# A change to a kernel

A Trainium2 kernel in Tile. Each change is traced through the code before it is run; then its result is given, and at the end why.

## The inputs

From the reference program:

~~~python
D_MODEL = 1024
BATCH = 1
SEQ = 512
DEPTH = 2
N_RET_HEADS = 4
RET_HEAD_DIM = 128
RET_WIDTH = N_RET_HEADS * RET_HEAD_DIM
POOL_WINDOWS = (2, 4, 8, 16)
POOL_GROUP_DIM = 128
POOL_WIDTH = len(POOL_WINDOWS) * POOL_GROUP_DIM
MIX_WIDTH = RET_WIDTH + POOL_WIDTH
IN_WIDTH = 4 * RET_WIDTH + POOL_WIDTH
CHUNK = 128
ROPE_BASE = 10000.0
CONV_WIDTH = 31
D_FF = -(-8 * D_MODEL // (3 * 256)) * 256
EPS = 1e-6
N_EVEN = (DEPTH + 1) // 2
N_ODD = DEPTH // 2
kernel_name = "retention_pool_conformer_hybrid"
_drawn_inputs = setup_inputs
def setup_inputs(seed: int = 0) -> dict:
    key = jax.random.key(seed)
    ks = jax.random.split(key, 24)
    f32 = jnp.float32
    def dense(k, shape, fan_in):
        return jax.random.normal(k, shape, f32) * (fan_in ** -0.5)
    def gain(k, shape):
        return 1.0 + 0.05 * jax.random.normal(k, shape, f32)
    def bias(k, shape):
        return 0.01 * jax.random.normal(k, shape, f32)
    return {
        "x": jax.random.normal(ks[0], (BATCH, SEQ, D_MODEL), f32),
        "positions": jnp.broadcast_to(jnp.arange(SEQ, dtype=jnp.int32), (BATCH, SEQ)),
        "mixer_norm_g": gain(ks[1], (DEPTH, D_MODEL)),
        "ffn_norm_g": gain(ks[2], (DEPTH, D_MODEL)),
        "final_norm_g": gain(ks[3], (D_MODEL,)),
        "ret_w_in": dense(ks[4], (N_EVEN, D_MODEL, IN_WIDTH), D_MODEL),
        "ret_norm_g": gain(ks[5], (N_EVEN, RET_WIDTH)),
        "pool_w": dense(ks[6], (N_EVEN, len(POOL_WINDOWS), POOL_GROUP_DIM, POOL_GROUP_DIM), POOL_GROUP_DIM),
        "pool_scale": gain(ks[7], (N_EVEN, POOL_WIDTH)),
        "mix_w_out": dense(ks[8], (N_EVEN, MIX_WIDTH, D_MODEL), MIX_WIDTH),
        "conv_w_pw1": dense(ks[9], (N_ODD, D_MODEL, 2 * D_MODEL), D_MODEL),
        "conv_b_pw1": bias(ks[10], (N_ODD, 2 * D_MODEL)),
        "conv_w_dw": dense(ks[11], (N_ODD, CONV_WIDTH, D_MODEL), CONV_WIDTH),
        "conv_b_dw": bias(ks[12], (N_ODD, D_MODEL)),
        "conv_ln_g": gain(ks[13], (N_ODD, D_MODEL)),
        "conv_ln_b": bias(ks[14], (N_ODD, D_MODEL)),
        "conv_w_pw2": dense(ks[15], (N_ODD, D_MODEL, D_MODEL), D_MODEL),
        "conv_b_pw2": bias(ks[16], (N_ODD, D_MODEL)),
        "ffn_w_gate": dense(ks[17], (DEPTH, D_MODEL, D_FF), D_MODEL),
        "ffn_w_up": dense(ks[18], (DEPTH, D_MODEL, D_FF), D_MODEL),
        "ffn_w_down": dense(ks[19], (DEPTH, D_FF, D_MODEL), D_FF),
    }
def setup_inputs(seed=0):
    import zlib
    import numpy as np
    out = dict(_drawn_inputs(seed))
    spreads = {}
    factors = {'ret_norm_g': 2.747,
     'conv_b_pw1': 8.0,
     'conv_b_dw': 6.593,
     'conv_ln_b': 22.095,
     'conv_b_pw2': 8.0,
     'pool_scale': 2.719,
     'conv_ln_g': 3.551}
    for name, (base, spread) in spreads.items():
        noise = np.random.default_rng([zlib.crc32(name.encode()), seed]).standard_normal(out[name].shape)
        drawn = base * np.exp(spread * noise) if base else spread * noise
        out[name] = __import__('jax').numpy.asarray(drawn.astype(out[name].dtype))
    for name, factor in factors.items():
        out[name] = (out[name] * factor).astype(out[name].dtype)
    return out
~~~

## The kernel

This version passes the check below. Parts that the changes do not touch are left out, as marked.

~~~python
from contextlib import ExitStack
import numpy as np
import concourse.bass as bass
import concourse.tile as tile
from concourse import mybir
from concourse._compat import with_exitstack
F32 = mybir.dt.float32
F32R = mybir.dt.float32r
I32 = mybir.dt.int32
AF = mybir.ActivationFunctionType
ALU = mybir.AluOpType
PSUM = bass.MemoryType.PSUM
P = 128
D = 1024
S = 512
KT = D // P
NT = S // P
H = 4
DFF = 2816
FT = DFF // P
FH = FT // 2
CW = 31
EPS = 1e-6
CHUNK = 2048
AHEAD = 1
WARM = 10
FULL = slice(0, S)
NDVE = 2
HALVES = (slice(0, S // 2), slice(S // 2, S))
_VEC = {}
# ... lines 31 to 35 left out
NVEC = _at
_CON = {}
# ... lines 38 to 41 left out
NCON = _at
TWO_PI = 6.283185307179586476925286766559
S1 = 2048.0
MAGIC = 12582912.0
# ... lines 46 to 51 left out
    for _ in range(n):
# ... lines 53 to 65 left out
def trunk(ctx: ExitStack, tc: tile.TileContext, a: dict):
    nc = tc.nc
    const = ctx.enter_context(tc.tile_pool(name="const", bufs=1))
    res = ctx.enter_context(tc.tile_pool(name="res", bufs=1))
    wp = ctx.enter_context(tc.tile_pool(name="wp", bufs=AHEAD + 1))
    xp = ctx.enter_context(tc.tile_pool(name="xp", bufs=1))
    wk = ctx.enter_context(tc.tile_pool(name="wk", bufs=2))
    sm = ctx.enter_context(tc.tile_pool(name="sm", bufs=2))
    pmm = ctx.enter_context(tc.tile_pool(name="pmm", bufs=3, space=PSUM))
    paux = ctx.enter_context(tc.tile_pool(name="paux", bufs=2, space=PSUM))
    vec = const.tile([P, NVEC], F32, name="vec")
    con = const.tile([P, NCON], F32, name="con")
    vg = const.tile([P, KT], F32, name="vg")
    def V(name, i=0, n=1):
        o, _ = _VEC[name]
        return vec[:, o + i:o + i + n]
    def C(name, i=0, n=None):
        o, w = _CON[name]
        return con[:, o + i:o + i + (w if n is None else n)]
    warm = sm.tile([P, 1], F32, tag="warm", name="warm", bufs=1)
# ... lines 86 to 89 left out
    ones = C("ones")
    zero = wk.tile([P, S], mybir.dt.bfloat16, tag="act", name="zero")
    nc.vector.memset(zero, 0.0)
    idle = paux.tile([P, S], F32, tag="aux", name="ps_idle")
    for _ in range(WARM):
# ... lines 95 to 103 left out
        for half in range(2):
# ... lines 105 to 109 left out
    def start_load():
        i = state["started"]
        if i >= len(plan):
            return
        state["started"] += 1
        name, j, kt, c = plan[i]
        raw = wp.tile([P, CHUNK], F32, tag="wr", name=f"wr{i}", bufs=AHEAD + 1)
        if i == 0:
            for k in range(KT):
                s = slice(k * c, (k + 1) * c)
                nc.sync.dma_start(X[:, k, :], xT[k])
                nc.sync.dma_start(raw[:, s], a[name][j][:, s])
            nc.sync.dma_start(con, a["con"])
        else:
            pieces = 4 if i == 1 else 1
            step = kt * c // pieces
            for k in range(pieces):
                s = slice(k * step, (k + 1) * step)
                nc.sync.dma_start(raw[:, s], a[name][j][:, s])
        raws[i] = raw
    def split_load(pieces=1):
        i = state["next"]
        if i >= len(plan):
            return
        if i not in raws:
            start_load()
        state["next"] += 1
        name, j, kt, c = plan[i]
        n = kt * c
        raw = raws.pop(i)
        wh = wp.tile([P, CHUNK], F32R, tag="wh", name=f"wh{i}")
        wl = wp.tile([P, CHUNK], F32R, tag="wl", name=f"wl{i}")
        ready[(name, j)] = (wh[:, :n].rearrange("p (k c) -> p k c", c=c),
                            wl[:, :n].rearrange("p (k c) -> p k c", c=c))
        pieces = KT if i == 0 else 4 if i == 1 else pieces
        step = n // pieces
        for k in range(pieces):
            s = slice(k * step, (k + 1) * step)
            nc.scalar.copy(wh[:, s], raw[:, s])
            nc.vector.tensor_tensor(wl[:, s], raw[:, s], wh[:, s].bitcast(F32), ALU.subtract)
            if i == 0:
                norm_input(k, vg[:, k:k + 1], None, xin)
            yield
    def chunk(name, j, ahead=AHEAD):
        i = state["used"]
        assert plan[i][:2] == (name, j), (plan[i], name, j)
        state["used"] += 1
        while state["next"] <= min(i + ahead, len(plan) - 1):
            for _ in split_load():
                pass
        return ready.pop((name, j))
    def mm3(out, wh, wl, xh, xl, start, stop):
        nc.tensor.matmul(out, lhsT=wh, rhs=xh, start=start, stop=False)
        nc.tensor.matmul(out, lhsT=wh, rhs=xl, start=False, stop=False)
        nc.tensor.matmul(out, lhsT=wl, rhs=xh, start=False, stop=stop)
    def feature_major(ps, wh, wl, xh, xl, cols=FULL, between={}):
        for k in range(KT):
            if k in between:
                between[k]()
            for i in range(2):
                c = slice(i * P, (i + 1) * P)
                mm3(ps[:, i, cols], wh[:, k, c], wl[:, k, c], xh[k][:, cols], xl[k][:, cols], k == 0, k == KT - 1)
    def split_scaled(h, l, src, scale):
        nc.scalar.activation(h, src, AF.Identity, scale=scale)
        nc.vector.scalar_tensor_tensor(l, src, scale, h.bitcast(F32), ALU.mult, ALU.subtract)
    def split(h, l, src):
        nc.scalar.copy(h, src)
        nc.vector.tensor_tensor(l, src, h.bitcast(F32), ALU.subtract)
    X = res.tile([P, KT, S], F32, name="X")
    xT = a["xT"].rearrange("(k p) s -> k p s", p=P)
    xin = None
    xgh = [None] * KT
    xgl = [None] * KT
    def norm_input(k, gain, acc, pool=None):
        pool = pool or xp
        xgh[k] = pool.tile([P, S], F32R, tag=f"xgh{k}", name=f"xgh{k}")
        xgl[k] = pool.tile([P, S], F32R, tag=f"xgl{k}", name=f"xgl{k}")
        split_scaled(xgh[k], xgl[k], X[:, k, :], gain)
        if acc is not None:
            square(k, acc)
    def square(k, acc):
        if k == 0:
            nc.scalar.activation(acc, X[:, 0, :], AF.Square)
        else:
            sq = wk.tile([P, S], F32, tag="sq", name=f"sq{k}")
            nc.scalar.activation(sq, X[:, k, :], AF.Square)
            nc.vector.tensor_tensor(acc, acc, sq, ALU.add)
    def rsqrt(v, n, tag):
        y = sm.tile([P, n], F32, tag=f"rs_y{tag}", name="rs_y")
        t = sm.tile([P, n], F32, tag=f"rs_t{tag}", name="rs_t")
        hv = sm.tile([P, n], F32, tag=f"rs_h{tag}", name="rs_h")
        half = sm.tile([P, n], I32, tag=f"rs_i{tag}", name="rs_i")
        nc.vector.tensor_single_scalar(half, v.bitcast(I32), 1, ALU.logical_shift_right)
        nc.vector.tensor_scalar(y.bitcast(I32), half, -1.0, float(0x5F3759DF), ALU.mult, ALU.add)
        nc.vector.tensor_scalar_mul(hv, v, -0.5)
        for _ in range(3):
            nc.vector.tensor_tensor(t, y, y, ALU.mult)
            nc.vector.tensor_tensor(t, t, hv, ALU.mult)
            nc.vector.scalar_tensor_tensor(y, t, 1.5, y, ALU.add, ALU.mult)
        return y
    def token_sums(acc, cols=FULL):
        ps = paux.tile([P, S], F32, tag="aux", name="ps_ms")
        n = (cols.stop - cols.start) // P
        for t in range(n):
            at = cols.start + t * P
            nc.tensor.matmul(ps[:, t:t + 1], lhsT=acc[:, at:at + P], rhs=ones, start=True, stop=True)
        return ps[:, :n]
    def spread(v, name, out=None):
        n = v.shape[1]
        ps = paux.tile([P, S], F32, tag="aux", name=f"ps_{name}")
        for t in range(n):
            nc.tensor.matmul(ps[:, t * P:(t + 1) * P], lhsT=v[:, t:t + 1].to_broadcast([P, P]),
                             rhs=ident, start=True, stop=True)
        if out is None:
            out = wk.tile([P, n * P], F32, tag=f"bc_{name}", name=f"bc_{name}", bufs=1)
        nc.scalar.copy(out, ps[:, :n * P])
        return out
    def inv_rms(acc, cols=FULL, out=None):
        ps = token_sums(acc, cols)
        n = ps.shape[1]
        v = sm.tile([P, n], F32, tag=f"ms{n}", name="ms")
        nc.vector.tensor_scalar(v, ps, 1.0 / D, EPS, ALU.mult, ALU.add)
        r = rsqrt(v, n, f"a{n}")
        return r, spread(r, "rms", out)
    def new_acc():
        return wk.tile([P, S], F32, tag="acc", name="acc", bufs=1)
    def pair(name):
        return pmm.tile([P, 2, S], F32, tag="mm", name=name)
    def add_residual(j, ps, gain=None, acc=None, bias=None):
        xx = X[:, 2 * j:2 * j + 2, :]
        if bias is None:
            nc.vector.tensor_tensor(xx, ps, xx, ALU.add)
        else:
            for i in range(2):
                nc.vector.scalar_tensor_tensor(X[:, 2 * j + i, :], ps[:, i, :], bias(2 * j + i),
                                               X[:, 2 * j + i, :], ALU.add, ALU.add)
        if acc is not None:
            for i in range(2):
# ... lines 248 to 250 left out
                else:
                    square(k, acc)
    def both(ap):
        return ap.unsqueeze(1).to_broadcast([P, 2, S])
    def mixer():
        nonlocal xin
        with ExitStack() as m:
            mx = m.enter_context(tc.tile_pool(name="mx", bufs=1, reuse_waits="tile"))
            xin = mx
            acc = new_acc()
            wh0, wl0 = chunk("w_qk", 0)
            HP, HS = P // 2, S // 2
            posi = mx.tile([P, HS], I32, tag="u", name="posi")
            for i in range(2):
                nc.sync.dma_start(posi[i * HP:(i + 1) * HP], a["pos"][i * HS:(i + 1) * HS].partition_broadcast(HP))
            nc.sync.dma_start(vec, a["vec"])
            qk = [xp.tile([P, S], F32, tag=f"xgh{i}", name=f"qk{i}") for i in range(8)]
            pss = [pair("ps_qk0")]
            feature_major(pss[0], wh0, wl0, xgh, xgl)
            for k in range(KT):
                square(k, acc)
            rtok, rb = inv_rms(acc)
            ang = mx.tile([P, HS], F32, tag="win", name="ang", bufs=2)
            kq = mx.tile([P, HS], F32, tag="win", name="kq", bufs=2)
            cosr = mx.tile([P, S], F32, name="cosr")
            sinr = mx.tile([P, S], F32, name="sinr")
            nc.vector.tensor_copy(ang, posi)
            nc.vector.tensor_scalar_mul(ang, ang, C("invf"))
            for scale, bits, n in ((S1, 5, 10), (1.0, 12, 4)):
                nc.vector.tensor_scalar(kq, ang, 1.0 / (TWO_PI * scale), MAGIC, ALU.mult, ALU.add)
                nc.vector.tensor_scalar_sub(kq, kq, MAGIC)
                for c in _parts(bits, n):
                    nc.vector.scalar_tensor_tensor(ang, kq, -c * scale, ang, ALU.mult, ALU.add)
            nc.vector.tensor_scalar(ang, ang, 3.1415925, -3.1415925, ALU.min, ALU.max)
            nc.scalar.activation(kq, ang, AF.Abs)
            nc.vector.tensor_scalar(kq, kq, -1.0, TWO_PI / 4, ALU.mult, ALU.add)
            for src in range(2):
                ps_, ts_ = slice(src * HP, (src + 1) * HP), slice(src * HS, (src + 1) * HS)
                for dst in range(2):
                    pd = slice(dst * HP, (dst + 1) * HP)
                    nc.scalar.activation(cosr[pd, ts_], kq[ps_], AF.Sin)
                    nc.scalar.activation(sinr[pd, ts_], ang[ps_], AF.Sin, scale=1.0 - 2.0 * dst)
            nc.vector.tensor_tensor(cosr, cosr, rb, ALU.mult)
            nc.vector.tensor_tensor(sinr, sinr, rb, ALU.mult)
            for j in range(4):
                if j:
                    pss.append(pair(f"ps_qk{j}"))
                    feature_major(pss[j], *chunk("w_qk", j), xgh, xgl)
                for i in range(2):
                    q = qk[2 * j + i]
                    b = wk.tile([P, S], F32, tag="act", name="rot")
                    nc.vector.tensor_tensor(q, pss[j][:, i, :], cosr, ALU.mult)
                    nc.vector.tensor_tensor(b[:HP], pss[j][HP:, i, :], sinr[HP:], ALU.mult)
                    nc.vector.tensor_tensor(b[HP:], pss[j][:HP, i, :], sinr[:HP], ALU.mult)
                    nc.vector.tensor_tensor(q, q, b, ALU.add)
            dec = mx.tile([P, H, S], F32, name="dec")
            nc.sync.dma_start(dec, a["dec"].rearrange("h p s -> p h s"))
            pw = wk.tile([P, 4, P], F32, tag="gu", name="pw")
            pwh = mx.tile([P, 4, P], F32R, name="pwh")
            pwl = mx.tile([P, 4, P], F32R, name="pwl")
            nc.sync.dma_start(pw, a["pool_w"].rearrange("g c d -> c g d"))
            split(pwh, pwl, pw)
            mh = [None] * KT
            ml = [None] * KT
            for g in range(4):
                mh[4 + g] = mx.tile([P, S], F32R, name=f"mh{4 + g}")
                ml[4 + g] = mx.tile([P, S], F32R, name=f"ml{4 + g}")
            def pool_group(gi, ps):
                w = (2, 4, 8, 16)[gi]
                u = mx.tile([P, 16 + S], F32, tag="u", name="u")
# ... lines 321 to 323 left out
                while d < w:
                    nxt = mx.tile([P, 16 + S], F32, tag="win", name="win", bufs=2)
# ... lines 326 to 328 left out
                y = wk.tile([P, S], F32, tag="act", name="y")
# ... lines 330 to 332 left out
                yh = mx.tile([P, S], F32R, tag="yh", name="yh")
                yl = mx.tile([P, S], F32R, tag="yl", name="yl")
                split(yh, yl, y)
                po = paux.tile([P, S], F32, tag="aux", name=f"ps_p{gi}")
# ... lines 337 to 361 left out
            v = [xp.tile([P, S], F32, tag=f"xgl{t}", name=f"v{t}") for t in range(NT)]
            token_major("v", lambda t, ps: nc.vector.tensor_scalar_mul(v[t], ps, rtok[:, t:t + 1]))
            pos_ = [pair(f"ps_o{i}") for i in range(2)]
            for h in range(H):
                sT = []
                for j in range(NT):
                    n = S - j * P
                    ps = paux.tile([P, S], F32, tag="aux", name=f"ps_s{h}{j}")
                    nc.tensor.matmul(ps[:, :n], lhsT=qk[4 + h][:, j * P:(j + 1) * P], rhs=qk[h][:, j * P:],
                                     start=True, stop=True)
                    s = mx.tile([P, n], F32, tag=f"sT{j}", name=f"sT{h}{j}", bufs=2)
# ... lines 373 to 379 left out
            ret = [xp.tile([P, S], F32, tag=f"xgl{t}", name=f"ret{t}") for t in range(NT)]
            st = sm.tile([P, NT * H, 6], F32, name="st", bufs=1)
            ag = sm.tile([P, NT * H, 2], F32, name="ag", bufs=1)
# ... lines 383 to 391 left out
            var = sm.tile([P, NT * H], F32, name="var", bufs=1)
# ... lines 393 to 398 left out
            def gate(t, ps):
                sg = xp.tile([P, S], F32, tag=f"xgl{4 + t}", name=f"sg{t}")
                nc.scalar.activation(sg, ps, AF.Silu, scale=rtok[:, t:t + 1])
                nc.vector.tensor_tensor(ret[t], ret[t], sg, ALU.mult)
            token_major("g", gate)
            acc = new_acc()
            for j2 in range(2):
                ws = [chunk("w_o", 2 * j2 + jj) for jj in range(2)]
                pss = [pair(f"ps_wo{2 * j2 + jj}") for jj in range(2)]
                for ks in ((4, 5, 6, 7), (0, 1, 2, 3)):
                    for jj in range(2):
                        wh, wl = ws[jj]
                        for k in ks:
                            if mh[k] is None:
                                pt = paux.tile([P, S], F32, tag="aux", name=f"ps_t{k}")
                                for t in range(NT):
                                    nc.tensor.transpose(pt[:, t * P:(t + 1) * P], ret[t][:, k * P:(k + 1) * P], ident)
                                mh[k] = mx.tile([P, S], F32R, tag=f"xgh{k}", name=f"mh{k}")
                                ml[k] = mx.tile([P, S], F32R, tag=f"xgl{k}", name=f"ml{k}")
                                split_scaled(mh[k], ml[k], pt, V("ret_g", k))
                            for i in range(2):
                                mm3(pss[jj][:, i, :], wh[:, k, i * P:(i + 1) * P], wl[:, k, i * P:(i + 1) * P],
                                    mh[k], ml[k], k == 4, k == 3)
                for jj in range(2):
                    add_residual(2 * j2 + jj, pss[jj], lambda k: V("ffn_g", k), acc)
            return acc
    def ffn(layer, acc, gain):
        with tc.tile_pool(name=f"hp{layer}", bufs=FH + 2, reuse_waits="tile") as hp:
            return ffn_in(layer, acc, gain, hp)
    def ffn_in(layer, acc, gain, hp):
        nacc = rb = None
        for half in range(2):
            hh, hl = [], []
            for f in range(FH):
                wh, wl = chunk(f"w_gu{layer}", half * FH + f)
                ps = pair(f"ps_gu{f}")
                feature_major(ps, wh, wl, xgh, xgl)
                if rb is None:
                    _, rb = inv_rms(acc)
                t = wk.tile([P, 2, S], F32, tag="gu", name="gu")
                s = wk.tile([P, S], F32, tag="act", name="act")
                nc.vector.tensor_tensor(t, ps, both(rb), ALU.mult)
                nc.scalar.activation(s, t[:, 0, :], AF.Silu)
                nc.vector.tensor_tensor(s, s, t[:, 1, :], ALU.mult)
                hh.append(hp.tile([P, S], F32R, tag="hh", name=f"hh{f}"))
                hl.append(hp.tile([P, S], F32R, tag="hl", name=f"hl{f}"))
                split(hh[f], hl[f], s)
            if half:
                nacc = new_acc()
            for j in range(3 if gain is None and half else 4):
                ps = pair(f"ps_dn{j}")
                for i in range(2):
                    down(ps, i, *chunk(f"w_dn{layer}", half * 8 + 2 * j + i), hh, hl)
                add_residual(j, ps, gain, nacc)
        if gain is None:
            finish(hh, hl, nacc)
        return nacc
    def down(ps, i, wh, wl, hh, hl, cols=FULL, between={}):
        for f in range(FH):
            if f in between:
                between[f]()
            mm3(ps[:, i, cols], wh[:, f, :], wl[:, f, :], hh[f][:, cols], hl[f][:, cols], f == 0, f == FH - 1)
    def finish(hh, hl, acc):
        A, B = HALVES
        for k in range(6):
            nc.scalar.activation(X[:, k, :], X[:, k, :], AF.Identity, scale=V("fin_g", k))
        ps = pair("ps_dn3")
        pts, stats = {}, {}
        def tail_add(i, cols):
            x = X[:, 6 + i, cols]
            nc.vector.tensor_tensor(x, ps[:, i, cols], x, ALU.add)
            sq = wk.tile([P, S // 2], F32, tag="sq", name="sqf")
            nc.scalar.activation(sq, x, AF.Square)
            nc.vector.tensor_scalar_mul(x, x, V("fin_g", 6 + i))
            return sq
        def turn(t, ks):
            if t not in pts:
                pts[t] = pair(f"ps_x{t}")
            for k in ks:
                nc.tensor.transpose(pts[t][:, k // 4, k % 4 * P:(k % 4 + 1) * P], X[:, k, t * P:(t + 1) * P], ident)
        def sums(cols, sqs):
            ps_ = stats[cols.start] = paux.tile([P, S], F32, tag="aux", name="ps_fs")
            for t in range(2):
                for n, src in enumerate([acc[:, cols]] + sqs):
                    nc.tensor.matmul(ps_[:, t:t + 1], lhsT=src[:, t * P:(t + 1) * P], rhs=ones,
                                     start=n == 0, stop=n == len(sqs))
        def scale_rows(cols):
            v = sm.tile([P, 2], F32, tag="ms2", name="ms")
            nc.vector.tensor_scalar(v, stats[cols.start][:, :2], 1.0 / D, EPS, ALU.mult, ALU.add)
            r = rsqrt(v, 2, "a2")
            for t in range(2):
                at = cols.start // P + t
                o = [wk.tile([P, S], F32, tag=g, name="o") for g in ("gu", "act")]
                nc.scalar.mul(o[0], pts[at][:, 0, :], r[:, t:t + 1])
                nc.vector.tensor_scalar_mul(o[1], pts[at][:, 1, :], r[:, t:t + 1])
                for i, q in enumerate((nc.scalar, nc.sync)):
                    q.dma_start(a["out"][at * P:(at + 1) * P, i * S:(i + 1) * S], o[i])
        w6 = chunk("w_dn1", 14)
        w7 = chunk("w_dn1", 15)
# ... lines 498 to 501 left out
        def at3():
            sums(A, [s6, s7])
            turn(0, range(8))
        def at6():
            turn(1, range(8))
# ... lines 507 to 515 left out
    def conv(acc):
        with ExitStack() as m:
            cx = m.enter_context(tc.tile_pool(name="cx", bufs=1, reuse_waits="tile"))
            cw = m.enter_context(tc.tile_pool(name="cw", bufs=2, reuse_waits="tile"))
            W = CW + S
            HS = S // 2
            rb = None
            d = cx.tile([P, KT, S], F32, name="d")
            zl = cx.tile([P, KT, S], F32R, name="zl")
            zh = cx.tile([P, KT, S], F32R, name="zh")
            dsum = new_acc()
            mus = cx.tile([P, S], F32, name="mus")
            lrs = cx.tile([P, S], F32, name="lrs")
            us, Rs, dgs = {}, {}, {}
            def gated(j, ps, cols):
                n = cols.stop - cols.start
                if j not in us:
                    us[j] = cw.tile([P, W], F32, tag="uv" if j < NDVE else "u", name=f"u{j}")
                    nc.vector.memset(us[j][:, :CW], 0.0)
                t = wk.tile([P, 2, n], F32, tag="gu", name="gu")
                s = wk.tile([P, n], F32, tag="act", name="act")
                nc.vector.tensor_tensor(t, ps[:, :, cols], rb[:, cols].unsqueeze(1).to_broadcast([P, 2, n]), ALU.mult)
                nc.scalar.activation(s, t[:, 1, :], AF.Sigmoid, bias=V("b_pw1", 8 + j))
                nc.vector.scalar_tensor_tensor(us[j][:, CW + cols.start:CW + cols.stop], t[:, 0, :], V("b_pw1", j), s,
                                               ALU.add, ALU.mult)
                if j < NDVE:
                    return
                if j not in Rs:
                    Rs[j] = cw.tile([P, 4, 28 + S], F32, tag="R", name=f"R{j}")
                    dgs[j] = cw.tile([P, 4, 8, 32], F32, tag="dg", name=f"dg{j}")
                    nc.gpsimd.tensor_tensor(
                        dgs[j].rearrange("p i g c -> p (i g) c"),
                        V("dw", 32 * j, 32).unsqueeze(2).to_broadcast([P, 32, 32]),
                        C("mask32").unsqueeze(1).to_broadcast([P, 32, 32]), ALU.mult)
                lo, hi = cols.start + 28 if cols.start else 0, cols.stop + 28
                for q in range(4):
                    nc.sync.dma_start(Rs[j][32 * q:32 * q + 32, :, lo:hi],
                                      us[j][:, q + lo:q + hi])
            def conv_tile(j, cols, between={}):
                if j < NDVE:
                    o = d[:, j, cols]
                    for q in range(CW):
                        at = slice(1 + q + cols.start, 1 + q + cols.stop)
                        if q == 0:
                            nc.vector.tensor_scalar(o, us[j][:, at], V("dwc", CW * j), V("b_dw", j), ALU.mult, ALU.add)
                        else:
                            nc.vector.scalar_tensor_tensor(o, us[j][:, at], V("dwc", CW * j + q), o, ALU.mult, ALU.add)
                else:
                    ps = paux.tile([P, S], F32, tag="aux", name=f"ps_c{j}")
                    n = cols.stop - cols.start
                    for g in range(8):
                        if g in between:
                            between[g]()
                        for i in range(4):
                            nc.tensor.matmul(ps[32 * i:32 * i + 32, :n], lhsT=dgs[j][:, i, g, :],
                                             rhs=Rs[j][:, i, 4 * g + cols.start:4 * g + cols.stop],
                                             start=g == 0, stop=g == 7, skip_group_check=True)
                    return ps[:, :n]
            def product(j, ps, w, cols, between={}):
                nonlocal rb
                feature_major(ps, *w, xgh, xgl, cols, between)
                if rb is None:
                    _, rb = inv_rms(acc)
            NP = KT - 3
            s1 = dsum
            s2 = cx.tile([P, S], F32, name="s2")
            piv = mus
            def bias_tile(j, ps):
                nc.scalar.activation(d[:, j, :], ps, AF.Identity, bias=V("b_dw", j))
            def first_sums(j):
                if j == 0:
                    nc.vector.tensor_copy(dsum, d[:, 0, :])
                else:
                    nc.vector.tensor_tensor(dsum, dsum, d[:, j, :], ALU.add)
            def second_sums(j, cols):
                sq = s2 if j == 0 else wk.tile([P, cols.stop - cols.start], F32, tag="sq", name="sqc")
                nc.scalar.activation(sq, d[:, j, cols], AF.Square)
                if j:
                    nc.vector.tensor_tensor(s2[:, cols], s2[:, cols], sq, ALU.add)
            def pivot_tile(j, ps, cols):
                dj = d[:, j, cols]
                nc.vector.scalar_tensor_tensor(dj, ps, V("b_dw", j), piv[:, cols], ALU.add, ALU.subtract)
                nc.vector.tensor_tensor(s1[:, cols], s1[:, cols], dj, ALU.add)
                second_sums(j, cols)
            def two(ap):
                return ap.unsqueeze(1).to_broadcast([P, 2, HS])
            def stats(cols):
                p1, p2 = token_sums(s1, cols), token_sums(s2, cols)
                mean = sm.tile([P, 2], F32, tag="lm", name="mean", bufs=1)
                var = sm.tile([P, 2], F32, tag="lv", name="var", bufs=1)
                t = sm.tile([P, 2], F32, tag="lt", name="msq", bufs=1)
                nc.vector.tensor_scalar_mul(mean, p1, 1.0 / D)
                nc.vector.tensor_scalar(var, p2, 1.0 / D, EPS, ALU.mult, ALU.add)
                nc.vector.tensor_tensor(t, mean, mean, ALU.mult)
                nc.vector.tensor_tensor(var, var, t, ALU.subtract)
                return mean, rsqrt(var, 2, "a2")
            def centre(cols):
                for j in range(0, KT, 2):
                    dj = d[:, j:j + 2, cols]
                    nc.vector.tensor_tensor(dj, dj, two(mus[:, cols]), ALU.subtract)
            def swish(cols, between={}):
                for j in range(0, KT, 2):
                    if j in between:
                        between[j]()
                    dj = d[:, j:j + 2, cols]
                    nc.vector.tensor_tensor(dj, dj, two(lrs[:, cols]), ALU.mult)
                    for i in (j, j + 1):
                        nc.scalar.activation(d[:, i, cols], d[:, i, cols], AF.Silu, scale=V("ln_g", i), bias=V("ln_b", i))
                    if j:
                        split_z(j - 2, cols)
                split_z(KT - 2, cols)
            def split_z(j, cols):
                dj = d[:, j:j + 2, cols]
                nc.vector.tensor_copy(zh[:, j:j + 2, cols], dj)
                nc.vector.tensor_tensor(zl[:, j:j + 2, cols], dj, zh[:, j:j + 2, cols].bitcast(F32), ALU.subtract)
            for j in range(KT - 2):
                ps = pair(f"ps_pw{j}")
                product(j, ps, chunk("w_pw1", j), FULL)
                gated(j, ps, FULL)
                if j > NDVE:
                    bias_tile(j - 1, conv_tile(j - 1, FULL))
            for j in range(NDVE):
                conv_tile(j, FULL)
            for j in range(NP):
                first_sums(j)
            A, B = HALVES
            zhs = [zh[:, k, :] for k in range(KT)]
            zls = [zl[:, k, :] for k in range(KT)]
            row = {}
            def pivot():
                v = sm.tile([P, NT], F32, tag="lp", name="piv", bufs=1)
                nc.vector.tensor_scalar_mul(v, token_sums(dsum), 1.0 / (NP * P))
                row["piv"] = v
            def note(name, f, *args):
                row[name] = f(*args)
            with tc.manual_schedule(engines={mybir.EngineType.PE, mybir.EngineType.DVE, mybir.EngineType.Activation,
                                             mybir.EngineType.SP}):
                p6, p7 = [pair(f"ps_pw{j}") for j in (6, 7)]
                w6 = chunk("w_pw1", 6)
                start_load()
                product(6, p6, w6, A, {4: pivot, 7: lambda: spread(row["piv"], "mu", piv)})
                gated(6, p6, A)
                nc.vector.scalar_tensor_tensor(s1, piv, -float(NP), dsum, ALU.mult, ALU.add)
                for j in range(NP):
                    nc.vector.tensor_tensor(d[:, j, :], d[:, j, :], piv, ALU.subtract)
                    second_sums(j, FULL)
                c5 = conv_tile(5, FULL)
                w7 = chunk("w_pw1", 7, 0)
                product(7, p7, w7, A)
                start_load()
                pivot_tile(5, c5, FULL)
                gated(7, p7, A)
                product(6, p6, w6, B)
                c6 = conv_tile(6, A)
                gated(6, p6, B)
                for _ in split_load():
                    pass
                pivot_tile(6, c6, A)
                product(7, p7, w7, B)
                gated(7, p7, B)
                warm = sm.tile([P, 1], F32, tag="warm", name="warm2", bufs=1)
                nc.scalar.activation(warm, ones, AF.Silu)
                load = split_load(2)
                next(load)
                pivot_tile(7, conv_tile(7, A), A)
                c6 = conv_tile(6, B, {4: lambda: note("A", stats, A)})
                pivot_tile(6, c6, B)
                c7 = conv_tile(7, B, {0: lambda: spread(row["A"][0], "mu", mus[:, A]),
                                      2: lambda: spread(row["A"][1], "lrs", lrs[:, A])})
                centre(A)
                swish(A, {4: lambda: pivot_tile(7, c7, B)})
                w0 = chunk("w_pw2", 0, 0)
                w1 = chunk("w_pw2", 1, 0)
                q0, q1 = [pair(f"ps_p2{j}") for j in range(2)]
                feature_major(q0, *w0, zhs, zls, A, {4: lambda: note("B", stats, B),
                                                     7: lambda: spread(row["B"][0], "mu", mus[:, B])})
                next(load)
                centre(B)
                feature_major(q1, *w1, zhs, zls, A, {3: lambda: spread(row["B"][1], "lrs", lrs[:, B])})
                swish(B)
                feature_major(q0, *w0, zhs, zls, B)
                feature_major(q1, *w1, zhs, zls, B)
            nacc = new_acc()
            for j in range(4):
                ps = (q0, q1)[j] if j < 2 else pair(f"ps_p2{j}")
                if j >= 2:
                    feature_major(ps, *chunk("w_pw2", j), zhs, zls)
                add_residual(j, ps, lambda k: V("ffn_g", 8 + k), nacc, bias=lambda k: V("b_pw2", k))
            return nacc
    acc = mixer()
    acc = ffn(0, acc, lambda k: V("mix_g", 8 + k))
    acc = conv(acc)
    acc = ffn(1, acc, None)
def _chunks(w, cols, kt=None):
    K, M = w.shape
    kt = K // P if kt is None else kt
    n = K // (kt * P)
    a = w.reshape(n, kt, P, M // cols, cols).transpose(0, 3, 2, 1, 4)
    return np.ascontiguousarray(a).reshape(n * (M // cols), P, kt * cols)
def _paired(a, b):
    K, M = a.shape
    return np.stack([a.reshape(K, M // P, P), b.reshape(K, M // P, P)], 2).reshape(K, 2 * M)
def _cols(v):
    return np.asarray(v).reshape(-1, P).T
def _constants():
# ... lines 721 to 726 left out
    half = P // 2
    inv = f(10000.0) ** (-np.arange(half, dtype=f) / f(half))
    con[:, _CON["invf"][0]] = np.tile(inv.astype(f), 2)
# ... lines 730 to 737 left out
def kernel(**inputs):
# ... lines 739 to 767 left out
    for name, v in ins.items():
        v = np.ascontiguousarray(v)
        arrays[f"in_{name}"] = v
        args[name] = nc.dram_tensor(f"in_{name}", v.shape, mybir.dt.from_np(v.dtype), kind="ExternalInput").ap()
    args["out"] = nc.dram_tensor("out_0", (S, D), F32, kind="ExternalOutput").ap()
# ... lines 773 to 777 left out
~~~

## The check

Each version is built for the chip and then run in the instruction-level simulator with its race detector on. The run must end, and the outputs must be finite and agree with the reference within bounds. A version can fail by a data race, a semaphore race, a deadlock, NaN or inf, wrong values, a read of memory that it has not written, or a refusal by the build. The simulator fills memory that was never written with NaN and refuses most reads of bytes that still belong to an earlier tile. Tile gives a tile its slot at its first write; tiles of one tag take their slots in the order in which the code first writes them, while other ready work may be reordered; a deadlock over slots is found when the kernel is built. The race detector takes semaphore waits and drains, with what follows from them, as order. Queue order serves between TensorE's matmuls and transposes, except in the row-tile case below; on another engine it does not order a compute instruction's write after an earlier compute instruction's read, whatever the distance. It also counts as data races, when nothing orders them, two engines on one PSUM bank and 32-partition quadrant, reads included; two matmuls from different row tiles of one tiling mode into one bank and quadrant; and two Pool instructions in which different Q7 cores both read or both write the same 16 partitions, the cores being counted from each operand's start partition. A wait on an engine's compute instruction covers its earlier compute instructions. Most reads of SBUF or PSUM bytes last written under another tensor's name are refused, padding included.

## Change 1, to the kernel above

~~~diff
--- before.py
+++ after.py
@@ -162,8 +162,8 @@
         nc.tensor.matmul(out, lhsT=wh, rhs=xh, start=start, stop=False)
         nc.tensor.matmul(out, lhsT=wh, rhs=xl, start=False, stop=False)
         nc.tensor.matmul(out, lhsT=wl, rhs=xh, start=False, stop=stop)
-    def feature_major(ps, wh, wl, xh, xl, cols=FULL, between={}):
-        for k in range(KT):
+    def feature_major(ps, wh, wl, xh, xl, cols=FULL, between={}, ks=range(KT)):
+        for k in ks:
             if k in between:
                 between[k]()
             for i in range(2):
@@ -224,13 +224,10 @@
             out = wk.tile([P, n * P], F32, tag=f"bc_{name}", name=f"bc_{name}", bufs=1)
         nc.scalar.copy(out, ps[:, :n * P])
         return out
-    def inv_rms(acc, cols=FULL, out=None):
-        ps = token_sums(acc, cols)
-        n = ps.shape[1]
-        v = sm.tile([P, n], F32, tag=f"ms{n}", name="ms")
-        nc.vector.tensor_scalar(v, ps, 1.0 / D, EPS, ALU.mult, ALU.add)
-        r = rsqrt(v, n, f"a{n}")
-        return r, spread(r, "rms", out)
+    def inv_rms(acc):
+        v = sm.tile([P, NT], F32, tag="ms", name="ms")
+        nc.vector.tensor_scalar(v, token_sums(acc), 1.0 / D, EPS, ALU.mult, ALU.add)
+        return rsqrt(v, NT, "a4")
     def new_acc():
         return wk.tile([P, S], F32, tag="acc", name="acc", bufs=1)
     def pair(name):
@@ -269,7 +266,12 @@
             feature_major(pss[0], wh0, wl0, xgh, xgl)
             for k in range(KT):
                 square(k, acc)
-            rtok, rb = inv_rms(acc)
+            rtok = inv_rms(acc)
+            pss.append(pair("ps_qk1"))
+            row = {}
+            feature_major(pss[1], *chunk("w_qk", 1), xgh, xgl,
+                          between={5: lambda: row.update(rb=spread(rtok, "rms"))})
+            rb = row["rb"]
             ang = mx.tile([P, HS], F32, tag="win", name="ang", bufs=2)
             kq = mx.tile([P, HS], F32, tag="win", name="kq", bufs=2)
             cosr = mx.tile([P, S], F32, name="cosr")
@@ -289,19 +291,20 @@
                 for dst in range(2):
                     pd = slice(dst * HP, (dst + 1) * HP)
                     nc.scalar.activation(cosr[pd, ts_], kq[ps_], AF.Sin)
-                    nc.scalar.activation(sinr[pd, ts_], ang[ps_], AF.Sin, scale=1.0 - 2.0 * dst)
+                    nc.scalar.activation(sinr[pd, ts_], ang[ps_], AF.Sin, scale=2.0 * dst - 1.0)
             nc.vector.tensor_tensor(cosr, cosr, rb, ALU.mult)
             nc.vector.tensor_tensor(sinr, sinr, rb, ALU.mult)
             for j in range(4):
-                if j:
+                if j > 1:
                     pss.append(pair(f"ps_qk{j}"))
                     feature_major(pss[j], *chunk("w_qk", j), xgh, xgl)
                 for i in range(2):
                     q = qk[2 * j + i]
                     b = wk.tile([P, S], F32, tag="act", name="rot")
+                    nc.scalar.copy(b[:HP], pss[j][HP:, i, :])
+                    nc.scalar.copy(b[HP:], pss[j][:HP, i, :])
                     nc.vector.tensor_tensor(q, pss[j][:, i, :], cosr, ALU.mult)
-                    nc.vector.tensor_tensor(b[:HP], pss[j][HP:, i, :], sinr[HP:], ALU.mult)
-                    nc.vector.tensor_tensor(b[HP:], pss[j][:HP, i, :], sinr[:HP], ALU.mult)
+                    nc.vector.tensor_tensor(b, b, sinr, ALU.mult)
                     nc.vector.tensor_tensor(q, q, b, ALU.add)
             dec = mx.tile([P, H, S], F32, name="dec")
             nc.sync.dma_start(dec, a["dec"].rearrange("h p s -> p h s"))
@@ -426,23 +429,30 @@
         with tc.tile_pool(name=f"hp{layer}", bufs=FH + 2, reuse_waits="tile") as hp:
             return ffn_in(layer, acc, gain, hp)
     def ffn_in(layer, acc, gain, hp):
-        nacc = rb = None
+        nacc = None
+        row = {}
         for half in range(2):
             hh, hl = [], []
+            def hidden(ps):
+                t = wk.tile([P, 2, S], F32, tag="gu", name="gu")
+                s = wk.tile([P, S], F32, tag="act", name="act")
+                nc.vector.tensor_tensor(t, ps, both(row["rb"]), ALU.mult)
+                nc.scalar.activation(s, t[:, 0, :], AF.Silu)
+                nc.vector.tensor_tensor(s, s, t[:, 1, :], ALU.mult)
+                hh.append(hp.tile([P, S], F32R, tag="hh", name=f"hh{len(hh)}"))
+                hl.append(hp.tile([P, S], F32R, tag="hl", name=f"hl{len(hl)}"))
+                split(hh[-1], hl[-1], s)
+            pss = []
             for f in range(FH):
                 wh, wl = chunk(f"w_gu{layer}", half * FH + f)
-                ps = pair(f"ps_gu{f}")
-                feature_major(ps, wh, wl, xgh, xgl)
-                if rb is None:
-                    _, rb = inv_rms(acc)
-                t = wk.tile([P, 2, S], F32, tag="gu", name="gu")
-                s = wk.tile([P, S], F32, tag="act", name="act")
-                nc.vector.tensor_tensor(t, ps, both(rb), ALU.mult)
-                nc.scalar.activation(s, t[:, 0, :], AF.Silu)
-                nc.vector.tensor_tensor(s, s, t[:, 1, :], ALU.mult)
-                hh.append(hp.tile([P, S], F32R, tag="hh", name=f"hh{f}"))
-                hl.append(hp.tile([P, S], F32R, tag="hl", name=f"hl{f}"))
-                split(hh[f], hl[f], s)
+                pss.append(pair(f"ps_gu{f}"))
+                late = {}
+                if not half and f == 1:
+                    r = inv_rms(acc)
+                    late = {5: lambda: row.update(rb=spread(r, "rms"))}
+                feature_major(pss[-1], wh, wl, xgh, xgl, between=late)
+                while pss and row:
+                    hidden(pss.pop(0))
             if half:
                 nacc = new_acc()
             for j in range(3 if gain is None and half else 4):
@@ -519,7 +529,6 @@
             cw = m.enter_context(tc.tile_pool(name="cw", bufs=2, reuse_waits="tile"))
             W = CW + S
             HS = S // 2
-            rb = None
             d = cx.tile([P, KT, S], F32, name="d")
             zl = cx.tile([P, KT, S], F32R, name="zl")
             zh = cx.tile([P, KT, S], F32R, name="zh")
@@ -527,7 +536,7 @@
             mus = cx.tile([P, S], F32, name="mus")
             lrs = cx.tile([P, S], F32, name="lrs")
             us, Rs, dgs = {}, {}, {}
-            def gated(j, ps, cols):
+            def gated(j, ps, cols, between=lambda: None):
                 n = cols.stop - cols.start
                 if j not in us:
                     us[j] = cw.tile([P, W], F32, tag="uv" if j < NDVE else "u", name=f"u{j}")
@@ -536,6 +545,7 @@
                 s = wk.tile([P, n], F32, tag="act", name="act")
                 nc.vector.tensor_tensor(t, ps[:, :, cols], rb[:, cols].unsqueeze(1).to_broadcast([P, 2, n]), ALU.mult)
                 nc.scalar.activation(s, t[:, 1, :], AF.Sigmoid, bias=V("b_pw1", 8 + j))
+                between()
                 nc.vector.scalar_tensor_tensor(us[j][:, CW + cols.start:CW + cols.stop], t[:, 0, :], V("b_pw1", j), s,
                                                ALU.add, ALU.mult)
                 if j < NDVE:
@@ -571,26 +581,16 @@
                                              rhs=Rs[j][:, i, 4 * g + cols.start:4 * g + cols.stop],
                                              start=g == 0, stop=g == 7, skip_group_check=True)
                     return ps[:, :n]
-            def product(j, ps, w, cols, between={}):
-                nonlocal rb
-                feature_major(ps, *w, xgh, xgl, cols, between)
-                if rb is None:
-                    _, rb = inv_rms(acc)
-            NP = KT - 3
+            PV = (NDVE, NDVE + 1)
             s1 = dsum
             s2 = cx.tile([P, S], F32, name="s2")
             piv = mus
             def bias_tile(j, ps):
                 nc.scalar.activation(d[:, j, :], ps, AF.Identity, bias=V("b_dw", j))
-            def first_sums(j):
-                if j == 0:
-                    nc.vector.tensor_copy(dsum, d[:, 0, :])
-                else:
-                    nc.vector.tensor_tensor(dsum, dsum, d[:, j, :], ALU.add)
             def second_sums(j, cols):
-                sq = s2 if j == 0 else wk.tile([P, cols.stop - cols.start], F32, tag="sq", name="sqc")
+                sq = s2 if j == PV[0] else wk.tile([P, cols.stop - cols.start], F32, tag="sq", name="sqc")
                 nc.scalar.activation(sq, d[:, j, cols], AF.Square)
-                if j:
+                if j != PV[0]:
                     nc.vector.tensor_tensor(s2[:, cols], s2[:, cols], sq, ALU.add)
             def pivot_tile(j, ps, cols):
                 dj = d[:, j, cols]
@@ -609,43 +609,60 @@
                 nc.vector.tensor_tensor(t, mean, mean, ALU.mult)
                 nc.vector.tensor_tensor(var, var, t, ALU.subtract)
                 return mean, rsqrt(var, 2, "a2")
-            def centre(cols):
-                for j in range(0, KT, 2):
-                    dj = d[:, j:j + 2, cols]
-                    nc.vector.tensor_tensor(dj, dj, two(mus[:, cols]), ALU.subtract)
-            def swish(cols, between={}):
-                for j in range(0, KT, 2):
-                    if j in between:
-                        between[j]()
-                    dj = d[:, j:j + 2, cols]
-                    nc.vector.tensor_tensor(dj, dj, two(lrs[:, cols]), ALU.mult)
-                    for i in (j, j + 1):
-                        nc.scalar.activation(d[:, i, cols], d[:, i, cols], AF.Silu, scale=V("ln_g", i), bias=V("ln_b", i))
-                    if j:
-                        split_z(j - 2, cols)
-                split_z(KT - 2, cols)
+            def centre(j, cols):
+                dj = d[:, j:j + 2, cols]
+                nc.vector.tensor_tensor(dj, dj, two(mus[:, cols]), ALU.subtract)
+            def swish(j, cols):
+                dj = d[:, j:j + 2, cols]
+                nc.vector.tensor_tensor(dj, dj, two(lrs[:, cols]), ALU.mult)
+                for i in (j, j + 1):
+                    nc.scalar.activation(d[:, i, cols], d[:, i, cols], AF.Silu, scale=V("ln_g", i), bias=V("ln_b", i))
             def split_z(j, cols):
                 dj = d[:, j:j + 2, cols]
                 nc.vector.tensor_copy(zh[:, j:j + 2, cols], dj)
                 nc.vector.tensor_tensor(zl[:, j:j + 2, cols], dj, zh[:, j:j + 2, cols].bitcast(F32), ALU.subtract)
+            row = {}
+            def pivot():
+                nc.vector.tensor_tensor(dsum, d[:, PV[0], :], d[:, PV[1], :], ALU.add)
+                v = sm.tile([P, NT], F32, tag="lp", name="piv", bufs=1)
+                nc.vector.tensor_scalar_mul(v, token_sums(dsum), 1.0 / (2 * P))
+                row["piv"] = v
+            def into_sums(j):
+                dj = d[:, j, :]
+                nc.vector.tensor_tensor(dj, dj, piv, ALU.subtract)
+                if j not in PV:
+                    nc.vector.tensor_tensor(s1, s1, dj, ALU.add)
+                second_sums(j, FULL)
+            pss = []
             for j in range(KT - 2):
-                ps = pair(f"ps_pw{j}")
-                product(j, ps, chunk("w_pw1", j), FULL)
-                gated(j, ps, FULL)
+                late = {}
+                if j == 1:
+                    r = inv_rms(acc)
+                    late = {5: lambda: row.update(rb=spread(r, "rms"))}
+                pss.append(pair(f"ps_pw{j}"))
+                feature_major(pss[j], *chunk("w_pw1", j), xgh, xgl, between=late)
+                if j:
+                    rb = row["rb"]
+                    for i in (0, 1) if j == 1 else (j,):
+                        gated(i, pss[i], FULL)
                 if j > NDVE:
-                    bias_tile(j - 1, conv_tile(j - 1, FULL))
+                    ps = conv_tile(j - 1, FULL)
+                if j == PV[1] + 2:
+                    pivot()
+                    spread(row["piv"], "mu", piv)
+                    nc.vector.scalar_tensor_tensor(s1, piv, -2.0, dsum, ALU.mult, ALU.add)
+                    for i in PV:
+                        into_sums(i)
+                    if j - 1 in PV:
+                        bias_tile(j - 1, ps)
+                    else:
+                        pivot_tile(j - 1, ps, FULL)
             for j in range(NDVE):
                 conv_tile(j, FULL)
-            for j in range(NP):
-                first_sums(j)
+                into_sums(j)
             A, B = HALVES
             zhs = [zh[:, k, :] for k in range(KT)]
             zls = [zl[:, k, :] for k in range(KT)]
-            row = {}
-            def pivot():
-                v = sm.tile([P, NT], F32, tag="lp", name="piv", bufs=1)
-                nc.vector.tensor_scalar_mul(v, token_sums(dsum), 1.0 / (NP * P))
-                row["piv"] = v
             def note(name, f, *args):
                 row[name] = f(*args)
             with tc.manual_schedule(engines={mybir.EngineType.PE, mybir.EngineType.DVE, mybir.EngineType.Activation,
@@ -653,46 +670,57 @@
                 p6, p7 = [pair(f"ps_pw{j}") for j in (6, 7)]
                 w6 = chunk("w_pw1", 6)
                 start_load()
-                product(6, p6, w6, A, {4: pivot, 7: lambda: spread(row["piv"], "mu", piv)})
+                feature_major(p6, *w6, xgh, xgl, A)
                 gated(6, p6, A)
-                nc.vector.scalar_tensor_tensor(s1, piv, -float(NP), dsum, ALU.mult, ALU.add)
-                for j in range(NP):
-                    nc.vector.tensor_tensor(d[:, j, :], d[:, j, :], piv, ALU.subtract)
-                    second_sums(j, FULL)
                 c5 = conv_tile(5, FULL)
                 w7 = chunk("w_pw1", 7, 0)
-                product(7, p7, w7, A)
+                feature_major(p7, *w7, xgh, xgl, A)
                 start_load()
                 pivot_tile(5, c5, FULL)
                 gated(7, p7, A)
-                product(6, p6, w6, B)
+                feature_major(p6, *w6, xgh, xgl, B)
                 c6 = conv_tile(6, A)
                 gated(6, p6, B)
                 for _ in split_load():
                     pass
                 pivot_tile(6, c6, A)
-                product(7, p7, w7, B)
-                gated(7, p7, B)
-                warm = sm.tile([P, 1], F32, tag="warm", name="warm2", bufs=1)
-                nc.scalar.activation(warm, ones, AF.Silu)
+                pivot_tile(7, conv_tile(7, A), A)
+                feature_major(p7, *w7, xgh, xgl, B, {4: lambda: note("A", stats, A),
+                                                     7: lambda: spread(row["A"][0], "mu", mus[:, A])})
+                centre(0, A)
+                gated(7, p7, B, lambda: centre(2, A))
+                c6 = conv_tile(6, B, {2: lambda: spread(row["A"][1], "lrs", lrs[:, A])})
                 load = split_load(2)
-                next(load)
-                pivot_tile(7, conv_tile(7, A), A)
-                c6 = conv_tile(6, B, {4: lambda: note("A", stats, A)})
+                swish(0, A)
+                centre(4, A)
+                swish(2, A)
+                split_z(0, A)
+                centre(6, A)
+                swish(4, A)
+                split_z(2, A)
                 pivot_tile(6, c6, B)
-                c7 = conv_tile(7, B, {0: lambda: spread(row["A"][0], "mu", mus[:, A]),
-                                      2: lambda: spread(row["A"][1], "lrs", lrs[:, A])})
-                centre(A)
-                swish(A, {4: lambda: pivot_tile(7, c7, B)})
+                swish(6, A)
+                split_z(4, A)
                 w0 = chunk("w_pw2", 0, 0)
                 w1 = chunk("w_pw2", 1, 0)
                 q0, q1 = [pair(f"ps_p2{j}") for j in range(2)]
-                feature_major(q0, *w0, zhs, zls, A, {4: lambda: note("B", stats, B),
-                                                     7: lambda: spread(row["B"][0], "mu", mus[:, B])})
+                feature_major(q0, *w0, zhs, zls, A, ks=range(2))
+                pivot_tile(7, conv_tile(7, B), B)
+                split_z(6, A)
                 next(load)
-                centre(B)
-                feature_major(q1, *w1, zhs, zls, A, {3: lambda: spread(row["B"][1], "lrs", lrs[:, B])})
-                swish(B)
+                feature_major(q0, *w0, zhs, zls, A, {5: lambda: note("B", stats, B)}, ks=range(2, KT))
+                next(load)
+                feature_major(q1, *w1, zhs, zls, A, {0: lambda: spread(row["B"][0], "mu", mus[:, B]),
+                                                     5: lambda: spread(row["B"][1], "lrs", lrs[:, B])})
+                centre(0, B)
+                centre(2, B)
+                for j in range(0, KT, 2):
+                    swish(j, B)
+                    if j < 4:
+                        centre(j + 4, B)
+                    if j:
+                        split_z(j - 2, B)
+                split_z(6, B)
                 feature_major(q0, *w0, zhs, zls, B)
                 feature_major(q1, *w1, zhs, zls, B)
             nacc = new_acc()
~~~

### Trace

1. The diff, hunk by hunk.
- `feature_major` gains `ks=range(KT)`.
- `inv_rms` returns only the [P, 4] row. Its tag becomes "ms", and callers now issue `spread`.
- `mixer`: a second pair `ps_qk1` is opened early, with `spread` inside its product at k = 5. The sign of `sinr` flips, and ScalarE copies the swapped halves into `b`.
- `ffn_in`: `hidden(ps)` is deferred until `row["rb"]` exists.
- `conv`: `gated` takes a callback. The pivot comes from tiles `PV = (2, 3)`, and `into_sums` replaces `first_sums`. `centre` and `swish` go pair by pair.
- Manual block: new order on PE, DVE, ACT and SP. `load = split_load(2)` keeps its line, but its first `next(load)` moves down below `w1 = chunk("w_pw2", 1, 0)`.

2. `feature_major` with `ks`. Does a split range break the accumulation group? The call with `ks=range(2)` issues k = 0, 1 with start at k = 0. The call with `range(2, KT)` issues k = 2..7 with stop at k = 7. The start flag is `k == 0`, so it is set once per half `i`, and each `i` is its own 2 KiB bank of q0. Nothing else writes q0 between the calls, so the group stays whole.

3. Rotation sign. Before, `b[:HP]` was ps[HP:] times sinr[HP:], where dst = 1 gives scale -1. Now sinr[:HP] has dst = 0 and scale -1, and it multiplies the same half. For `b[HP:]`, both versions have scale +1. The two copies read PSUM on ScalarE and write fp32 to SBUF, which is legal. `b` has all 128 partitions written before `tensor_tensor(b, b, sinr)`. The ScalarE and VectorE reads of the same PSUM bank would collide unordered, but Tile orders same-bank pairs within one tensor. The values agree.

4. Mixer slots. Tag "mm" has 3 slots of two banks, and `ps_qk0` and `ps_qk1` take two. Tag "aux" has 2 slots, used by `token_sums` and then `spread`. `chunk("w_qk", 1)` runs with ahead 1, so chunk 2 is split into chunk 0's slot, whose readers ended with pss[0]. The dictionary is filled by the callback at k = 5, before `rb = row["rb"]`. Here the order is free of cycles.

5. `ffn_in`. At f = 0 of half 0, `row` is empty and pss holds one pair. At f = 1 the callback fills `row`, then `hidden` runs for both pairs in order. At f = 2 it runs once. In half 1, `row` is non-empty from the start. Each half defines `hidden` over its own `hh` and `hl`, and each list receives 11 tiles. This closes on `while pss and row:`.

6. The conv loop, j = 0..5. `gated(0)` and `gated(1)` run at j = 1, after `rb = row["rb"]`. At j = 3, 4, 5, `conv_tile(2)`, `(3)` and `(4)` run. Who writes d[:, 2] and d[:, 3] before `pivot()` reads them? The writer is `bias_tile(j - 1, ps)` under `if j - 1 in PV`. As the diff indents it, that test stands at the level of `pivot()`, inside `if j == PV[1] + 2:`. That body runs only at j = 5, where j - 1 = 4 is not in PV. Then `bias_tile` never runs, and `tensor_tensor(dsum, d[:, PV[0], :], d[:, PV[1], :])` reads bytes without a writer. This would surface as an unwritten read once the program runs.

7. Sums, supposing d[2] and d[3] hold values. s1 = d2 + d3 - 2·piv. `into_sums` of 0 and 1 and `pivot_tile` of 4..7 add the rest, so all eight tiles are in s1. `s2` is first written by `second_sums(2)`, because `j == PV[0]`. The arithmetic agrees.

8. Weight chunks in the manual block. Let b be the plan index of w_pw1 0. The assert in `chunk` fixes the plan order as the order of use, so w_pw2 0, 1, 2 are b+8, b+9, b+10.
- After `chunk("w_pw1", 5)`, next = b+7.
- `chunk("w_pw1", 6)` has ahead 1, so b+7 is split and next = b+8. `start_load()` brings in b+8.
- `chunk("w_pw1", 7, 0)` splits nothing. `start_load()` brings in b+9.
- `for _ in split_load()` splits b+8 into the slot of w_pw1 6, whose last reader, the B product, is already issued. Now next = b+9.

9. What does `load = split_load(2)` do? `split_load` contains `yield`, so the call runs none of its body and next stays b+9. Before the change the immediate `next(load)` took b+9. Now `chunk("w_pw2", 0, 0)` finds next = b+9 > b+8 and pops b+8. `chunk("w_pw2", 1, 0)` has i = b+9 and `while state["next"] <= min(i + ahead, ...)` holds, so it splits b+9 itself, into the slot of w_pw1 7. next = b+10. Both "wh" slots (`AHEAD + 1` = 2) now hold w0 and w1.

10. The first `next(load)` follows `split_z(6, A)`. Its body reads i = b+10, which is w_pw2 2. It is not in `raws`, so `start_load()` issues its DMA. The "wr" slots are free, as the raws of b+8 and b+9 are consumed. Then `nc.scalar.copy(wh[:, s], raw[:, s])` is the first write of the third "wh" tile. It needs w0's slot.

11. When is w0 released? Its last readers are the matmuls of `feature_major(q0, *w0, zhs, zls, B)`, near the end of the block. They read zh and zl in B, written by `split_z(…, B)`, which reads d after the Silu activations of `swish(j, B)`. Those activations stand on ScalarE after the copy of step 10. Could the scheduler move them ahead? `tc.manual_schedule` names Activation, DVE and PE, so the code order holds on these queues. The Trainium skill (PSUM page) gives ScalarE and VectorE strict FIFO queues, so the hardware does not pass the copy either. The cycle is: ScalarE copy, w0's release, q0's B matmuls, `split_z` B, `swish` B, ScalarE behind the copy. The "wl" subtraction on VectorE closes the same ring through `split_z`.

12. The rest of the block. `row["A"]` is set at k = 4 and read at k = 7. `c6` and `c7` take aux slots in the order of their readers, and `spread` of B's mean follows `note("B", …)`. `gated(7, p7, B, …)` calls `centre(2, A)` after `row["A"]` is spread. None of these is a fault that precedes the ring.

13. Weighing. Two faults stand: the slot ring of steps 9 to 11, and the missing writer of d[2] and d[3] in step 6. The ring depends on no timing and is met while the slots are assigned at build. The unwritten read needs the program to run. The expected end is a deadlock over the "wh" slots, found by the build.

Verdict before the run: it deadlocks (chance of passing: 3 in 100).

### Result

The version deadlocked.

~~~text
DeadlockException: Deadlock detected!
Tile wh62_4794 (needed by I-4796, InstTensorCopy from kernel.py::148) is waiting for a slot of tag 'wh' of pool 'wp' (bufs=2); all of that tag's slots are held by wh60_4533, wh61_4734.
Tile wr64_5145 (needed by I-5146, InstDMACopy from kernel.py::128) is waiting for a slot of tag 'wr' of pool 'wp' (bufs=2); all of that tag's slots are held by wr62_4792, wr63_5074.
If the tiles on a line above must be live at the same time, raise bufs= for their tag or give some of them another tag.
  line 801, in kernel: with tile.TileContext(nc) as tc:
~~~

## Trying a fix

Steps 9 to 11 hold: wh60 and wh61 are `w0` and `w1`, and wh62, written by the first `next(load)`, waits for `w0`. That call must split chunk 61 before `w1` is fetched. The `bias_tile` indentation of step 6 is mended too.

~~~diff
--- before.py
+++ after.py
@@ -654,8 +654,8 @@
                     for i in PV:
                         into_sums(i)
-                    if j - 1 in PV:
-                        bias_tile(j - 1, ps)
-                    else:
-                        pivot_tile(j - 1, ps, FULL)
+                if j - 1 in PV:
+                    bias_tile(j - 1, ps)
+                elif j > NDVE:
+                    pivot_tile(j - 1, ps, FULL)
             for j in range(NDVE):
                 conv_tile(j, FULL)
@@ -703,5 +703,4 @@
                 split_z(4, A)
                 w0 = chunk("w_pw2", 0, 0)
-                w1 = chunk("w_pw2", 1, 0)
                 q0, q1 = [pair(f"ps_p2{j}") for j in range(2)]
                 feature_major(q0, *w0, zhs, zls, A, ks=range(2))
@@ -709,4 +708,5 @@
                 split_z(6, A)
                 next(load)
+                w1 = chunk("w_pw2", 1, 0)
                 feature_major(q0, *w0, zhs, zls, A, {5: lambda: note("B", stats, B)}, ks=range(2, KT))
                 next(load)
~~~

The first `next(load)` now takes chunk 61 into the slot of `w7`, whose readers are already issued; the second finishes it before q1 reads it. Chunk 62 waits until after the block. Tiles 2 and 3 get `bias_tile` at j = 3 and 4, and tile 4 gets `pivot_tile` at j = 5. The remaining risk is another fault in the manual order or the aux slots, which a recount does not show. Chance of passing: 88 in 100.

The patched version passed the check.

The run confirms that the two fixes together pass; neither was tested alone, and the patched version was not run on a chip. The patch cures both faults: chunk 61 is split in two pieces through `load`, and d[2] and d[3] get their writer. It adds no order beyond what the change intended and gives up no part of it. `w1 = chunk("w_pw2", 1, 0)` could also stand after the second `next(load)`.

## Why change 1 failed

A generator claims its item at its first `next()`, not where it is made, and a tile takes its slot at its first write. The first rule is visible in `split_load`; the second comes from the stated check. Before the change, the `next(load)` directly under `load = split_load(2)` claimed w_pw2 1 ahead of both `chunk` calls, so `chunk` merely popped it.

The `wr` line is likely secondary: `wr62` cannot free before the blocked split reads it, and `wr64` queues behind it and `wr63`.

The second fault has its own rule: every tile that `pivot()` reads needs a write that comes before that read in program order. Before the change, `bias_tile` stood under `if j > NDVE:` and ran for tiles 2 and 3.

On a chip. The build stops while the instructions are being ordered, so no program exists and nothing reaches a chip.

The trace in hindsight. The verdict before the run was right. Step 9 decided it, with steps 10 and 11 closing the ring.

Step 12 has a small false detail: "`c6` and `c7` take aux slots". The changed code has no `c7`; it writes `pivot_tile(7, conv_tile(7, B), B)`.

The second fault of step 6 holds on the printed indentation. Its unwritten read was never run, since the build stopped first. In the patch, `elif j > NDVE:` keeps `pivot_tile` from the passes j = 0, 1 and 2, which have no `ps` from `conv_tile`.

To carry over. When a change moves the first `next()` of a generator that claims work from a shared counter, recount which item each later caller claims, and whether its slot's last readers need anything queued behind the new tile's first write under a manual schedule.
